# A change to a kernel

A Trainium2 kernel in raw Bass. Each change is traced through the code before it is run; then its result is given, and at the end why.

## The inputs

From the reference program:

~~~python
D_MODEL = 1024
BATCH = 1
SEQ = 256
DEPTH = 2
HEAD_DIM = 64
MIX_WIDTH = D_MODEL
FOX_HEADS = MIX_WIDTH // (4 * HEAD_DIM)
MOBA_HEADS = MIX_WIDTH // (4 * HEAD_DIM)
RWKV_HEADS = MIX_WIDTH // (2 * HEAD_DIM)
FOX_WIDTH = FOX_HEADS * HEAD_DIM
MOBA_WIDTH = MOBA_HEADS * HEAD_DIM
RWKV_WIDTH = RWKV_HEADS * HEAD_DIM
RWKV_DECAY_LORA = 64
RWKV_ICLR_LORA = 64
RWKV_GATE_LORA = 160
RWKV_GN_EPS = 64e-5
FOX_IN = 3 * FOX_WIDTH + FOX_HEADS
MOBA_IN = 3 * MOBA_WIDTH
RWKV_IN = 3 * RWKV_WIDTH + RWKV_DECAY_LORA + RWKV_ICLR_LORA + RWKV_GATE_LORA
IN_WIDTH = FOX_IN + MOBA_IN + RWKV_IN
FOX_QBLOCK = 128
MOBA_BLOCK = 256
MOBA_TOPK = 3
MOBA_QCHUNK = 32
ROPE_THETA = 500000.0
ROPE_DIM = HEAD_DIM // 4
FFN_DIM = 2816
MEM_LEN = 256
XATTN_HEADS = 4
XATTN_HEAD_DIM = 128
XATTN_WIDTH = XATTN_HEADS * XATTN_HEAD_DIM
NORM_EPS = 1e-6
CONV_WIDTH = 512
CONV_KSIZE = 3
ATTN_HEADS = 8
ATTN_WIDTH = ATTN_HEADS * HEAD_DIM
IDX_HEADS = 8
IDX_DIM = 64
INDEX_TOPK = 256
Q_BLOCK = 128
def setup_inputs(seed=0):
    out = dict(first_inputs(seed))
    for name, value in second_inputs(seed + 1).items():
        if name != "x":
            out[name + "_2"] = value
    return out
def setup_inputs(seed=0):
    import zlib
    import numpy as np
    out = dict(_drawn_inputs(seed))
    spreads = {}
    factors = {'ffn1_norm': 2.978,
     'fox_q_gain': 8.0,
     'fox_k_gain': 8.0,
     'moba_q_gain': 8.0,
     'moba_k_gain': 8.0,
     'rwkv_k_k': 4.614,
     'rwkv_ln_w': 4.202,
     'rwkv_ln_b': 3.519,
     'xattn_norm': 8.0,
     'xattn_mem_norm': 8.0,
     'xattn_q_gain': 8.0,
     'xattn_k_gain': 8.0,
     'ffn2_norm': 3.615,
     'q_norm_g_2': 29.268,
     'k_norm_g_2': 32.713,
     'norm_g_2': 2.811,
     'pool_scale_2': 8.0}
    for name, (base, spread) in spreads.items():
        noise = np.random.default_rng([zlib.crc32(name.encode()), seed]).standard_normal(out[name].shape)
        drawn = base * np.exp(spread * noise) if base else spread * noise
        out[name] = __import__('jax').numpy.asarray(drawn.astype(out[name].dtype))
    for name, factor in factors.items():
        out[name] = (out[name] * factor).astype(out[name].dtype)
    return out
~~~

## The kernel

This version passes the check below. Parts that the changes do not touch are left out, as marked.

~~~python
import numpy as np
import concourse.bass as bass
from concourse import mybir
F32 = mybir.dt.float32
F32R = mybir.dt.float32r
BF16 = mybir.dt.bfloat16
I32 = mybir.dt.int32
ACT = mybir.ActivationFunctionType
ALU = mybir.AluOpType
AX = mybir.AxisListType.X
P = 128
S = 256
NT = S // P
D = 1024
# ... lines 15 to 19 left out
HD = 64
# ... lines 21 to 26 left out
UNITS2 = 4 * PG + 3 * 4 + 8
UNITS = DEPTH * (UNITS1 + UNITS2)
STREAM = UNITS + RING
assert UNITS1 % RING == 0 and UNITS2 % RING == 0
EPS = 1e-6
GN_EPS = 64e-5
# ... lines 33 to 42 stand in the diff
R_MU = 0
R_W0, R_A0, R_KK, R_KA, R_RK, R_LW, R_LB, R_GQ, R_GK = (ZR + 512 * i for i in range(9))
R_FB = ZR + 512 * 9
R_N = R_FB + 4
PW_NORM, PW_CONV, PW_N = 0, 8, 20
Q_GQ, Q_GK, Q_PS, Q_N = 0, 512, 1024, 1536
def constants():
# ... lines 50 to 55 left out
    c["ones64"] = np.concatenate([(s // 64 == 0), (s // 64 == 1)], 1)
    c["cum"] = np.concatenate([(s + P * k) <= np.arange(S)[None, :] for k in range(NT)], 1)
    i, j = s % 64, np.arange(64)[None, :]
    c["ident64"] = i == j
    c["mask4"] = np.concatenate([i < j, i <= j, i < j, i <= j], 1)
# ... lines 61 to 67 left out
    for g, w in enumerate((2, 4, 8, 16)):
# ... lines 69 to 95 left out
    def wait(self, *toks):
        for t in toks:
            if t is None:
                continue
            if isinstance(t, (list, tuple)):
                self.wait(*t)
            elif not isinstance(t.val, int):
                self.e.wait_ge(t.sem, t.val)
            elif self.seen.get(id(t.sem), 0) < t.val:
                self.seen[id(t.sem)] = t.val
                self.e.wait_ge(t.sem, t.val)
# ... lines 107 to 110 left out
class Program:
    def __init__(self, nc, a):
# ... lines 113 to 119 left out
        self.ev = {n: nc.alloc_semaphore(n) for n in
                   ("silu", "h_ready", "h_turned", "ht_hi", "ht_lo", "z_act", "z_dve")}
# ... lines 122 to 131 left out
        self.AHI, self.ALO = sb("a_hi", [P, 8, S], F32R), sb("a_lo", [P, 8, S], F32R)
# ... lines 133 to 139 left out
        self.top = 0
        self.PS = nc.alloc_psum_tensor("ps", [P, 8 * 512], F32)
# ... lines 142 to 147 left out
    def V(self, method, *args, after=(), **kw):
        self.dve.wait(self.last_v, *after)
        self.last_v = self.dve.done(method(*args, **kw))
        return self.last_v
    def A(self, out, in_, func, after=(), **kw):
        self.act.wait(*after)
        return self.act.done(self.act.e.activation(out, in_, func, **kw))
    def bank(self, b, n=512, nb=1):
        return self.PS[:, b * 512:b * 512 + (n if nb == 1 else nb * 512)]
    def mem(self, *shape):
        n = int(np.prod(shape))
        v = self.arena[:, self.top:self.top + n]
        self.top += n
        assert self.top <= self.arena_n, (self.top, self.arena_n)
# ... lines 162 to 168 left out
    def event(self, name, val):
        return Token(self.ev[name], val)
    def split_next(self):
        m = self.unit + AHEAD
        i = m % RING
        n = self.scope + m
        use = self.scope_use + m // RING
        self.act.e.wait_ge(self.s_load[i], use * 16 + 16)
        self.act.e.wait_ge(self.s_mm, n + 1)
        self.act.e.activation(self.whi[i][:, :, :], self.raw[i][:, :, :], ACT.Copy).then_inc(self.s_hi, 1)
# ... lines 179 to 192 stand in the diff
            mm(out, a_h, hi[:, kk, 0:w], start=start, stop=False, skip_group_check=True)
            mm(out, a_h, lo[:, kk, 0:w], start=False, stop=False, skip_group_check=True)
            last = mm(out, a_l, hi[:, kk, 0:w], start=False, stop=True, skip_group_check=True)
        last.then_inc(self.s_mm, 1)
        self.unit += 1
        return Token(self.s_mm, n + (RING + 1))
    def gemm(self, *args, **kw):
        return self.drain(self.gemm_steps(*args, **kw))
    def drain(self, steps):
        while True:
            try:
# ... lines 204 to 215 stand in the diff
        self.dve.wait(tok)
        t = self.dve.done(self.dve.e.tensor_scalar(out, ss, 1.0 / n, eps, ALU.mult, ALU.add))
        return self.power(out, t)
    def power(self, x, tok):
        self.pool.wait(tok)
        half = self.minus_half[:, 0:x.shape[1]]
        return self.pool.done(self.pool.e.tensor_tensor(x, x, half, ALU.pow))
    def turn(self, cols, banks, gain=None, kt0=0, ready=None):
        toks, left = [None] * kt0, {}
        for k, src in enumerate(cols):
            b = banks[k % len(banks)]
            self.pe.wait(ready[k] if isinstance(ready, list) else ready, left.get(b))
            for t in range(NT):
                ins = self.pe.e.transpose(self.bank(b)[:, t * P:(t + 1) * P], src[t], self.c("ident"))
            tp = self.pe.done(ins)
            self.act.wait(tp)
            ps = self.bank(b, S)
            scale = gain[:, k:k + 1] if gain is not None else 1.0
            th = self.act.done(self.act.e.activation(self.AHI[:, kt0 + k, :], ps, ACT.Copy, scale=scale))
            self.dve.wait(th)
            if gain is None:
                ins = self.dve.e.tensor_tensor(self.ALO[:, kt0 + k, :], ps, self.AHI[:, kt0 + k, :].bitcast(F32),
                                               ALU.subtract)
            else:
                ins = self.dve.e.scalar_tensor_tensor(self.ALO[:, kt0 + k, :], ps, scale,
                                                      self.AHI[:, kt0 + k, :].bitcast(F32), ALU.mult, ALU.subtract)
            left[b] = self.dve.done(ins)
            toks.append(left[b])
        return toks
    def norm_turn(self, src, gain, banks, halves, slot=0, junk=None):
        toks = self.turn([[src[:, t, k * P:(k + 1) * P] for t in range(NT)] for k in range(8)], banks, gain,
                         ready=[halves[k // 4] for k in range(8)])
        rs, ss = (self.SM[:, o:o + NT] for o in (72 + 4 * slot, 74 + 4 * slot))
        ta = None
        for t in range(NT):
            out = self.XN[:, t, :] if junk is None else junk
            ta = self.A(out, src[:, t, :], ACT.Square, after=[*halves, ta], accum_out=ss[:, t:t + 1])
# ... lines 253 to 255 left out
    def add_half(self, h, banks, scale, tok):
        self.dve.wait(tok)
        for t in range(NT):
            x = self.X[:, t, h * 512:(h + 1) * 512]
            ins = self.dve.e.scalar_tensor_tensor(x, self.bank(banks[t]), scale, x, ALU.mult, ALU.add)
        return self.dve.done(ins)
    def project(self, nk, toks, after=()):
        halves = []
        for h in range(2):
            tok = self.gemm([2 * h, 2 * h + 1], nk, toks=toks, after=after)
            halves.append(self.add_half(h, [2 * h, 2 * h + 1], 1.0, tok))
        return halves
    def ffn_in(self, j, toks=None):
        after = [] if toks else [self.event("h_ready", 2 * j)]
        for u in range(4):
            need = [toks[2 * u + 1]] if toks else []
            jobs = [(self.bank(4 + t), kk, 2 * u + kk, t, u == 0 and kk == 0) for kk in range(2) for t in range(NT)]
            tok = self.products(jobs, self.AHI, self.ALO, after=[*need, *(after if u == 0 else ())])
# ... lines 274 to 276 left out
        for t in range(NT):
            self.act.wait(tok)
            self.act.e.activation(self.SG[:, t, :], self.bank(4 + t, 256), ACT.Silu,
                                  scale=self.rs[0][t]).then_inc(self.ev["silu"], 1)
            self.dve.wait(self.event("silu", 2 * j + (t + 1)))
            self.dve.e.scalar_tensor_tensor(self.H[:, t, :], self.bank(4 + t)[:, 256:512], self.rs[0][t],
                                            self.SG[:, t, :], ALU.mult, ALU.mult).then_inc(self.ev["h_ready"], 1)
    def ffn_turn(self, j, first=False):
        self.pe.wait(self.event("h_ready", 2 * j + 2))
        if not first:
            self.pe.wait(self.event("ht_lo", 2 * j))
        for kk in range(2):
            for t in range(NT):
                ins = self.pe.e.transpose(self.bank(6 + kk)[:, t * P:(t + 1) * P],
                                          self.H[:, t, kk * P:(kk + 1) * P], self.c("ident"))
            ins.then_inc(self.ev["h_turned"], 1)
        for kk in range(2):
            self.act.wait(self.event("h_turned", 2 * j + (kk + 1)))
            self.act.e.activation(self.HHI[:, kk, :], self.bank(6 + kk, S), ACT.Copy).then_inc(self.ev["ht_hi"], 1)
            self.dve.wait(self.event("ht_hi", 2 * j + (kk + 1)))
            self.dve.e.tensor_tensor(self.HLO[:, kk, :], self.bank(6 + kk, S), self.HHI[:, kk, :].bitcast(F32),
                                     ALU.subtract).then_inc(self.ev["ht_lo"], 1)
    def ffn_out(self, j):
        toks = []
        for h in range(2):
            jobs = [(self.bank(2 * t + h), kk, kk, t, False) for kk in range(2) for t in range(NT)]
            toks.append(self.products(jobs, self.HHI, self.HLO,
                                      after=[self.event("ht_lo", 2 * j + 2)] if h == 0 else ()))
        return toks
    def loop(self, count, per, body):
        for e in self.engines:
            e.seen = {}
        outer, outer_use, n0, counts = self.scope, self.scope_use, self.unit, [e.n for e in self.engines]
        assert per % RING == 0
        with self.nc.Fori(0, count, engines=self.compute) as i:
            self.scope, self.scope_use = outer + i * per, outer_use + i * (per // RING)
            body(i)
            assert self.unit == n0 + per and counts == [e.n for e in self.engines]
        self.scope, self.scope_use, self.unit = outer, outer_use, n0 + count * per
        for e in self.engines:
            e.seen = {}
    def ffn(self, gain, jb, halves):
        toks = self.norm_turn(self.X, gain, [6, 7, 0, 1, 2, 3], halves)
# ... lines 320 to 324 left out
        self.ffn_turn(jb, first=jb == 0)
        def body(i):
            for u in range(2):
                j = i * 2 + (jb + 1 + u)
                self.ffn_in(j)
                self.ffn_out(j - 1)
                self.ffn_turn(j)
# ... lines 332 to 364 stand in the diff
            now = min(clocks, key=lambda c: (c[0], c[1]))
            try:
                now[0] += next(now[2]) * pace[now[1]]
            except StopIteration:
                clocks.remove(now)
    def head_norm(self, x, nh, hd, tmp, sm, ready, gain=None):
        e = self.dve
        e.wait(ready)
# ... lines 373 to 384 left out
    def rope(self, x, nh, half, cos, sin, tmp, ready):
        e = self.dve
        e.wait(ready)
        x1, x2 = x[:, :, 0:half], x[:, :, half:2 * half]
        cb, sb = (a.unsqueeze(1).to_broadcast([P, nh, half]) for a in (cos, sin))
# ... lines 390 to 392 left out
        e.e.tensor_tensor(v[:, 2], x2, cb, ALU.mult)
        t = e.done(e.e.tensor_tensor(x1, x1, cb, ALU.mult))
# ... lines 395 to 397 left out
    def turn_plain(self, dst, src, n, b, ready, gain=None, free=None, on=None):
        self.pe.wait(ready, free)
# ... lines 400 to 405 left out
        if e is self.act:
            return e.done(e.e.activation(dst, v, ACT.Copy, scale=gain if gain is not None else 1.0))
        if gain is not None:
            return e.done(e.e.tensor_scalar(dst, v, gain, None, ALU.mult))
        return e.done(e.e.tensor_copy(dst, v))
    def softmax_pv(self, nh, hd, SB, nk, v_of, out, PT, tok, free, banks_t, bank_o, res, small=32):
        dve, act, pe = self.dve, self.act, self.pe
        mx, sm = self.SM[:, small:small + nh], self.SM[:, small + 16:small + 16 + nh]
        dve.wait(tok)
# ... lines 415 to 425 left out
        nkt = nk // P
        per = 4
        todo = [(h, k) for h in range(nh) for k in range(nkt)]
        left, ready = {}, {}
        for g in range(0, len(todo), per):
            b = banks_t[(g // per) % len(banks_t)]
            part = todo[g:g + per]
            pe.wait(te[part[-1][0]], left.get(b), free)
            for n, (h, k) in enumerate(part):
# ... lines 435 to 438 left out
            dst = PT[:, g * P:(g + len(part)) * P]
            if e is act:
                left[b] = act.done(act.e.activation(dst, self.bank(b, len(part) * P), ACT.Copy))
            else:
                left[b] = dve.done(dve.e.tensor_copy(dst, self.bank(b, len(part) * P)))
            for h, k in part:
                ready[h, k] = left[b]
            yield 0.8
        for h in range(nh):
            for k in range(nkt):
                pe.wait(ready[h, k])
                n = todo.index((h, k))
                ins = pe.e.matmul(self.bank(bank_o)[:, h * hd:(h + 1) * hd], PT[:, n * P:(n + 1) * P], v_of(h, k),
# ... lines 452 to 459 left out
        res[:] = [self.last_v, tp]
        yield 0.8
    def load(self, name, dst, src):
        assert name not in self.loaded
        self.loaded[name] = True
        self.nc.scalar.dma_start(dst, src).then_inc(self.dma[name], 16)
        return Token(self.dma[name], self.layer_no * 16 + (self.dma_base[name] + 16))
    def attention(self, par, rows, t_z, banks):
        Z = self.Z
        act, pe = self.act, self.pe
        v = self.dve.e
        even, odd, bt = banks
        QT, KT, SB, PT = self.mem(2, S), self.mem(2, S), self.mem(4, S), self.mem(8 * P)
        for t_ in range(NT):
            self.last_v = yield from self.head_norm(Z[:, t_, ZQ:ZQ + 1024], 16, HD, SB.rearrange("p h k -> p (h k)"),
                                                    self.SM[:, 112:128], [self.last_v, t_z, par],
# ... lines 476 to 487 left out
        self.V(v.scalar_tensor_tensor, LF, f, 0.0, ab, ALU.min, ALU.subtract, after=[t])
# ... lines 489 to 508 left out
        free = None
        for fox in (True, False):
# ... lines 511 to 525 left out
            for qt in range(NT):
                nk = P * (qt + 1)
                qs = slice(qt * P, (qt + 1) * P)
                pe.wait(tq, t_lf, free, self.last_v)
# ... lines 530 to 544 left out
                for g in range(2):
                    ps = self.bank((even, odd)[g]).rearrange("p (s k) -> p s k", s=2)
                    dst = SB[:, g::2, :]
# ... lines 548 to 553 left out
                res = []
# ... lines 555 to 558 left out
    def rwkv(self, par, rows, lora, t_z, banks, base):
        Z, act, pe = self.Z, self.act, self.pe
        v = self.dve.e
        B0, B1, B2, B3, B4 = banks
        side_top, self.top = self.top, base
# ... lines 564 to 572 left out
        self.top = side_top
# ... lines 574 to 581 left out
        act.wait(t_z)
# ... lines 583 to 590 left out
        pool.wait(*shifted, par, t_z)
# ... lines 592 to 597 left out
        self.V(v.tensor_tensor, ZS, ZS, zt, ALU.subtract, after=[*shifted, par])
# ... lines 599 to 606 left out
        for t_ in range(NT):
# ... lines 608 to 708 left out
            ready = [self.last_v, self.last_v]
            xb, tb = (B1, B3), (B2, B4)
            for lv in range(1, 6):
                tx = []
                for g in range(2):
                    pe.wait(ready[g])
# ... lines 715 to 722 left out
                ready = []
# ... lines 724 to 784 left out
            later = self.group_norm(r, val, rows, GN, MU, sm3, bonus[t_], G[t_], [t_y, t_g])
        for _ in later:
            yield 1.5
    def group_norm(self, r, val, rows, tmp, MU, ss, bonus, gate, ready):
# ... lines 789 to 791 left out
        self.V(v.tensor_reduce, MU, h3(r), AX, ALU.add, after=ready)
# ... lines 793 to 802 left out
        self.V(v.tensor_tensor, h3(r), h3(r), bc(ss), ALU.mult, after=[t])
        yield
        self.V(v.tensor_tensor, r, r, rows[:, R_LW:R_LW + 512], ALU.mult)
        yield
        self.V(v.tensor_tensor, r, r, rows[:, R_LB:R_LB + 512], ALU.add)
# ... lines 808 to 811 left out
    def memory_kv(self, par, banks):
# ... lines 813 to 815 left out
        MEM = self.arena[:, self.top - 2048:self.top].rearrange("p (t d) -> p t d", t=NT)
        kt = self.KT.rearrange("p h k -> p (h k)")
# ... lines 818 to 821 left out
        toks = self.norm_turn(MEM, pv[:, PV_MEM:PV_MEM + 8], banks, [t_mem, t_mem], slot=1, junk=kt)
        rs = self.rs[1]
        yield 6
        b = banks[:2]
        tok = yield from self.gemm_steps(b, 8, toks=toks, after=[toks])
        t_k = [self.A(K[:, t, :], self.bank(b[t]), ACT.Copy, after=[tok, self.t_rs[1]], scale=rs[t])
               for t in range(NT)][-1]
        tok = yield from self.gemm_steps(b, 8, after=[t_k])
        self.t_v = [self.A(VV[:, t, :], self.bank(b[t]), ACT.Copy, after=[tok], scale=rs[t]) for t in range(NT)][-1]
        self.t_kt = []
        tmp, sm = self.Z[:, 0, ZK:ZK + 512], self.SM[:, 116:120]
        for t_ in range(NT):
            self.last_v = t = yield from self.head_norm(K[:, t_, :], 4, P, tmp, sm, [t_k, self.last_v])
            yield 1
            self.t_kt.append(self.turn_plain(self.KT[:, :, t_ * P:(t_ + 1) * P], K[:, t_, :], 4, banks[2], t,
                                             gain=pv[:, PV_XK:PV_XK + 1], free=self.t_kt[-1:]))
    def cross_attention(self, halves):
        mark = self.top
        pe, v, pv = self.pe, self.dve.e, self.PV
        Q = O = self.mem(NT, 512)
        QT = self.mem(4, S)
        buffers = [(self.mem(512), self.mem(4, S), self.mem(8 * P)) for _ in range(NT)]
        assert self.top <= mark + RWKV_WORDS
        toks = self.norm_turn(self.X, pv[:, PV_X:PV_X + 8], [4, 5, 6, 7], halves)
        tok = self.gemm([0, 1], 8, toks=toks)
        t_q = [self.A(Q[:, t, :], self.bank(t), ACT.Copy, after=[tok, self.t_rs[0]], scale=self.rs[0][t])
               for t in range(NT)]
        def tile(t):
            tmp, SB, PT = buffers[t]
            tn = yield from self.head_norm(Q[:, t, :], 4, P, tmp, self.SM[:, 4 * t:4 * t + 4],
                                           [t_q[t], *toks, self.last_v])
# ... lines 853 to 865 left out
            yield from self.softmax_pv(4, P, SB, S, lambda h, k: self.VV[:, k, h * P:(h + 1) * P], O[:, t, :], PT,
                                       ts, [self.t_v, ts], [2 + t, 4 + 2 * t], t, [], small=32 + 4 * t)
        self.weave(tile(0), tile(1))
        toks = self.turn([[O[:, t, k * P:(k + 1) * P] for t in range(NT)] for k in range(4)], [4, 5, 6, 7],
                         ready=self.last_v)
        self.top = mark
        return self.project(4, toks, after=[self.last_v])
    def block1(self):
        a = self.a
        self.top = 0
        self.XN, self.H, self.SG = self.mem(NT, D), self.mem(NT, 256), self.mem(NT, 256)
        rows, self.LORA, pv, self.Z = self.mem(R_N), self.mem(3, 512), self.mem(48), self.mem(NT, ZN)
        self.PV = pv
        fixed = self.top
# ... lines 880 to 889 stand in the diff
            self.t_turned = self.turn(sources(ZQ), [2], ready=(self.t_att, self.t_kt))
            yield 3
            yield from self.gemm_steps([0, 1], 4, toks=self.t_turned, after=[self.t_v])
        def layer(l):
            par = self.load("d_par", pv[:, 0:PV_N], a["pv1"][bass.ds(l, 1)].rearrange("a p n -> p (a n)"))
            t_rows = self.load("d_rows", rows, a["rows1"][bass.ds(l, 1)].rearrange("a b n -> (a b) n").to_broadcast(
                [P, R_N]))
# ... lines 897 to 903 stand in the diff
            rec = self.rwkv(t_rows, rows, lora, [*t_z, *toks], [3, 4, 5, 6, 7], fixed)
            self.weave(rec, side(par, t_rows, toks, fixed + RWKV_WORDS),
                       pace=(1.0, 1.25))
            self.gemm([2, 3], 4, toks=self.t_turned, after=[self.t_kt, self.t_turned])
            toks = self.turn(sources(0), [4, 5, 6, 7], kt0=4, ready=(self.t_rwkv,))
            halves = []
            for h in range(2):
                tok = self.gemm([2 * h, 2 * h + 1], 4, kt0=4, toks=toks, first=False)
                halves.append(self.add_half(h, [2 * h, 2 * h + 1], 1.0, tok))
            self.top = fixed
            halves = self.cross_attention(halves)
            self.ffn(pv[:, PV_FFN2:PV_FFN2 + 8], NJ, halves)
        self.layers(UNITS1, layer)
    def layers(self, per, layer):
# ... lines 918 to 921 left out
        assert hi - lo + 1 == len(sems)
        with self.nc.Fori(0, DEPTH, engines=self.compute) as l:
# ... lines 924 to 931 left out
            assert self.unit == per, (self.unit, per)
# ... lines 933 to 939 left out
    def block2(self):
# ... lines 941 to 943 left out
        self.top = 0
        self.XN = self.mem(NT, D)
        Pm, rows, PW, pv, band = self.mem(NT, PN), self.mem(Q_N), self.mem(4, P), self.mem(24), self.mem(4, NT, S)
        rest = self.top
        t_band = self.load_band(band)
        def col(t, name, n=512, skip=0):
            return Pm[:, t, PC[name] + skip:PC[name] + skip + n]
        def by_feature(t, name):
            return col(t, name, 1024).rearrange("p (k s) -> p k s", k=4)
        merged = [col(t, "mg", D) for t in range(NT)]
        ZT, BG, CV = by_feature(0, "cx"), by_feature(1, "cx"), by_feature(0, "cb")
        POT = col(1, "mg", 1024, 2 * D).rearrange("p (k s) -> p k s", k=4)
        def conv_and_pool(ready, par, t_rows, t_pw, b):
            left = None
            for g2 in range(2):
                pe.wait(ready["pu"], t_band, left)
                for g in range(2 * g2, 2 * g2 + 2):
                    for s in range(NT):
                        ins = pe.e.matmul(self.bank(b)[:, (g % 2) * S:(g % 2 + 1) * S],
                                          col(s, "pu")[:, g * P:(g + 1) * P], band[:, g, s, :], start=s == 0,
                                          stop=s == 1, skip_group_check=True)
                tp = pe.done(ins)
                left = self.A(POT[:, 2 * g2:2 * g2 + 2, :], self.bank(b).rearrange("p (k s) -> p k s", k=2), ACT.Copy,
                              after=[tp])
            yield 4
            for t in range(NT):
                pe.wait(left, t_pw)
                for g in range(4):
                    ins = pe.e.matmul(self.bank(b)[:, g * P:(g + 1) * P], POT[:, g, t * P:(t + 1) * P], PW[:, g, :],
                                      start=True, stop=True, skip_group_check=True)
                tp = pe.done(ins)
                left = self.V(v.tensor_tensor, col(t, "pu"), self.bank(b), rows[:, Q_PS:Q_PS + 512], ALU.mult,
                              after=[tp, t_rows, *ready["pg"]])
                self.t_pool = self.V(v.tensor_tensor, col(t, "pu"), col(t, "pu"), col(t, "pg"), ALU.mult)
                yield 1.5
            yield 0
            t_in = []
            for t in range(NT):
                self.V(v.tensor_tensor, col(t, "cc"), col(t, "cc"), col(t, "cx"), ALU.mult, after=[ready["cg"]])
                t_in = self.V(v.tensor_tensor, col(t, "cb"), col(t, "cb"), col(t, "cg"), ALU.mult)
            yield 2
            for dst, src in ((ZT, "cc"), (BG, "cb")):
                for t in range(NT):
                    left = self.turn_plain(dst[:, :, t * P:(t + 1) * P], col(t, src), 4, b, [t_in, left])
                    yield 1.5
            for k in range(4):
                w = [pv[:, PW_CONV + 3 * k + j:PW_CONV + 3 * k + j + 1] for j in range(3)]
                self.V(v.tensor_scalar, CV[:, k, :], ZT[:, k, :], w[2], None, ALU.mult, after=[left, par])
                for j in (1, 2):
                    y = CV[:, k, j:]
                    self.V(v.scalar_tensor_tensor, y, ZT[:, k, 0:S - j], w[2 - j], y, ALU.mult, ALU.add)
# ... lines 995 to 1011 stand in the diff
            left = ready["mg"]
            for h in range(2):
                tok = yield from self.gemm_steps([0, 1], 4, toks=[t1] * 4, after=[left])
# ... lines 1015 to 1022 stand in the diff
            self.t_side = left
        def layer(l):
            par = self.load("d_par", pv[:, 0:PW_N], a["pv2"][bass.ds(l, 1)].rearrange("a p n -> p (a n)"))
            t_rows = self.load("d_rows", rows, a["rows2"][bass.ds(l, 1)].rearrange("a b n -> (a b) n").to_broadcast(
# ... lines 1027 to 1047 stand in the diff
    def merge(self, merged, col, branch, h, banks, tok):
        v = self.dve.e
        for t in range(NT):
            g = col(t, "mg", 512, branch * D + h * 512)
            last = self.V(v.tensor_tensor, g, self.bank(banks[t]), g, ALU.mult, after=[tok])
            if branch:
                m = merged[t][:, h * 512:(h + 1) * 512]
                last = self.V(v.tensor_tensor, m, m, g, ALU.add)
        return last
    def load_band(self, band):
        self.nc.gpsimd.dma_start(band.rearrange("p g s t -> p (g s t)"), self.a["band"]).then_inc(self.s_tables, 16)
        return Token(self.s_tables, 32 + 16)
# ... lines 1060 to 1066 stand in the diff
        score, M2, SC = self.mem(S), self.mem(S), self.SM[:, 128:384]
        tmp = SB.rearrange("p a b -> p (a b)")
        IK2 = self.SM[:, 384:512]
        sm = self.SM[:, 0:16]
        cos, sin = (self.c(n).rearrange("p (t d) -> p t d", t=NT) for n in ("cos2", "sin2"))
        tq = []
        h8 = lambda x: x.rearrange("p (h d) -> p h d", h=8)
        for t in range(NT):
            t1 = self.rope(h8(col(t, "iq")), 8, 32, cos[:, t, :], sin[:, t, :], tmp, [self.last_v, t_p])
            self.last_v = t1
            yield 2
            tq.append(self.turn_plain(IQT[:, :, t * P:(t + 1) * P], col(t, "iq"), 4, s_banks[0], t1, free=tq[-1:]))
            ik = col(t, "ik", 64)
            t1 = self.rope(ik.unsqueeze(1), 1, 32, cos[:, t, :], sin[:, t, :], tmp, [self.last_v])
            self.last_v = t1
            for c in range(2):
                t1 = self.V(v.tensor_copy, IK2[:, c * 64:(c + 1) * 64], ik, after=tq)
            yield 1.5
            tq.append(self.turn_plain(IKT[:, t * P:(t + 1) * P].unsqueeze(1), IK2, 1, s_banks[1], t1))
        for t in range(NT):
            x = col(t, "q", 1024)
            t1 = yield from self.head_norm(x, 16, HD, tmp[:, 0:1024], sm, [self.last_v, t_rows],
                                           rows[:, Q_GQ:Q_GQ + 1024])
            t1 = self.rope(x.rearrange("p (h d) -> p h d", h=16), 16, 32, cos[:, t, :], sin[:, t, :], tmp,
                           [t1, self.last_v])
            self.last_v = t1
            yield 6
            for name, dst, b in (("q", QT, s_banks[2]), ("k", KT, s_banks[3])):
                tq.append(self.turn_plain(dst[:, :, t * P:(t + 1) * P], col(t, name), 4, b, t1, free=tq[-2:]))
            yield 1
        free = None
        last = t1
        def scores(A, B):
            pe.wait(tq, free, last)
            for h in range(8):
                bk, slot, po = s_banks[2 * (h // 4) + h % 2], (h // 2) % 2, HD * (h % 2)
                ins = pe.e.matmul(self.bank(bk)[:, slot * S:slot * S + nk], A[po:po + HD, h // 2, qs],
                                  B(h)[po:po + HD, 0:nk], start=True, stop=True, skip_group_check=True)
            return pe.done(ins)
        for qt in range(NT):
            nk = P * (qt + 1)
            qs = slice(qt * P, (qt + 1) * P)
            tp = scores(IQT, lambda h: IKT)
            yield 2
            act.wait(free, last)
            for n, bk in enumerate(s_banks):
                h0 = 4 * (n // 2) + n % 2
                t1 = self.A(SB[:, h0:h0 + 3:2, 0:nk], self.bank(bk).rearrange("p (s k) -> p s k", s=2)[:, :, 0:nk],
                            ACT.Relu, after=[tp], scale=HD ** -0.5)
            iw = col(qt, "iw", 8)
            sc = score[:, 0:nk]
            self.V(v.tensor_scalar, sc, SB[:, 0, 0:nk], iw[:, 0:1], None, ALU.mult, after=[t1])
            for h in range(1, 8):
                self.V(v.scalar_tensor_tensor, sc, SB[:, h, 0:nk], iw[:, h:h + 1], sc, ALU.mult, ALU.add)
            yield 4
            self.V(v.tensor_scalar, sc, sc, 8 ** -0.5, None, ALU.mult)
            self.V(v.tensor_tensor, sc[:, nk - P:nk], sc[:, nk - P:nk], self.c("causal"), ALU.add)
            top8 = self.SM[:, 104:112]
            work = [sc, SC[:, 0:nk]]
# ... lines 1126 to 1129 left out
            m2 = M2[:, 0:nk]
            self.V(v.tensor_scalar, m2, sc, -2e38, NEG, ALU.is_gt, ALU.mult)
            t_m = self.V(v.tensor_tensor, m2[:, nk - P:nk], m2[:, nk - P:nk], self.c("causal"), ALU.add)
            last = t1
            tp = scores(QT, lambda h: KT[:, h // 2, :])
            yield 2
            for n, bk in enumerate(s_banks):
                h0 = 4 * (n // 2) + n % 2
                t1 = self.V(v.scalar_tensor_tensor, SB[:, h0:h0 + 3:2, 0:nk],
                            self.bank(bk).rearrange("p (s k) -> p s k", s=2)[:, :, 0:nk], HD ** -0.5,
                            m2.unsqueeze(1).to_broadcast([P, 2, nk]), ALU.mult, ALU.add, after=[tp, t_m])
# ... lines 1141 to 1148 stand in the diff
        n = COFF["ident"][1]
        assert COFF["ident"][0] == 0
        nc.scalar.dma_start(self.C[:, 0:n], a["consts"][:, 0:n]).then_inc(self.s_start, 16)
        x = a["x"].rearrange("(t p) d -> p t d", p=P)
        nc.sync.dma_start(self.X[:, 0, :], x[:, 0, :]).then_inc(self.s_start, 16)
# ... lines 1154 to 1180 left out
        nc.vector.drain().then_inc(self.s_out, 1)
# ... lines 1182 to 1184 left out
def two_pi_parts():
    rest, parts = 2 * np.pi, []
    for bits in (2.0 ** 6, 2.0 ** 17):
        parts.append(float(np.floor(rest * bits) / bits))
        rest -= parts[-1]
    return parts + [float(np.float32(rest))]
TWO_PI = two_pi_parts()
PI_IN = float(np.nextafter(np.float32(np.pi), np.float32(0)))
def units(w, cols=None):
    k, n = w.shape
    pad = -n % 512
    if pad:
        w = np.concatenate([w, np.zeros((k, pad), w.dtype)], 1)
    return w.reshape(k // 256, 2, P, (n + pad) // 512, 512).transpose(3, 0, 2, 1, 4).reshape(-1, P, 1024)
def ffn_units(w_in, w_out):
    both = np.stack([w_in[:, :FFN].reshape(D, NJ, 256), w_in[:, FFN:].reshape(D, NJ, 256)], 2)
    both = both.reshape(4, 2, P, NJ, 512).transpose(3, 0, 2, 1, 4).reshape(NJ, 4, P, 1024)
    out = w_out.reshape(NJ, 2, P, 2, 512).transpose(0, 3, 2, 1, 4).reshape(NJ, 2, P, 1024)
    seq = [both[0]]
    for j in range(1, NJ):
        seq += [both[j], out[j - 1]]
    return np.concatenate(seq + [out[NJ - 1]])
def kernel(**inputs):
    import concourse.bacc as bacc
    from concourse.bass_utils import run_bass_kernel_spmd as run
    n = {k: np.asarray(v) for k, v in inputs.items()}
    seq, pv1, rows1, lora, pv2, rows2, poolw = [], [], [], [], [], [], []
    for l in range(DEPTH):
        w = n["mix_w_in"][l]
        f0, m0, r0 = 0, 772, 1540
        w = np.concatenate([w[:, r0:], w[:, 0:256], w[:, m0:m0 + 256], w[:, 256:512], w[:, m0 + 256:m0 + 512],
                            w[:, 512:768], w[:, m0 + 512:m0 + 768], w[:, 768:772]], 1)
        w_o = n["mix_w_out"][l]
        w_o = units(np.concatenate([w_o[:256], w_o[768:], w_o[256:768]]))
        seq += [ffn_units(n["ffn1_w_in"][l], n["ffn1_w_out"][l]), units(w), units(n["xattn_w_kv"][l]),
                w_o[[0, 1, 4, 5, 2, 3, 6, 7]], units(n["xattn_w_q"][l]), units(n["xattn_w_out"][l]),
                ffn_units(n["ffn2_w_in"][l], n["ffn2_w_out"][l])]
        pv1.append(np.concatenate([n[k][l].reshape(8, P).T for k in
# ... lines 1223 to 1225 left out
        rows1.append(np.concatenate([n["rwkv_mu"][l], n["rwkv_w0"][l], n["rwkv_a0"][l], n["rwkv_k_k"][l],
                                     n["rwkv_k_a"][l], n["rwkv_r_k"][l].reshape(-1), n["rwkv_ln_w"][l],
                                     n["rwkv_ln_b"][l], *four("fox_q_gain"), *four("moba_q_gain"),
                                     *four("fox_k_gain"), *four("moba_k_gain"), n["fox_f_bias"][l]])[None])
        g2 = n["rwkv_g2"][l]
        lora.append(np.stack([np.concatenate([n["rwkv_w2"][l], n["rwkv_a2"][l]]), g2[:P],
                              np.concatenate([g2[P:], np.zeros((P - 32, 512), g2.dtype)])]))
# ... lines 1233 to 1240 stand in the diff
                                   n["conv_w_2"][l].reshape(3, 4, P).transpose(2, 1, 0).reshape(P, 12)], 1))
        rows2.append(np.concatenate([np.tile(n["q_norm_g_2"][l], 8), np.tile(n["k_norm_g_2"][l], 8),
                                     n["pool_scale_2"][l]])[None])
        poolw.append(n["pool_w_2"][l])
    stream = np.concatenate(seq + [np.zeros((RING, P, 1024), np.float32)])
    assert stream.shape[0] == STREAM, (stream.shape, STREAM)
    arrays = {"stream": stream, "pv1": np.stack(pv1), "rows1": np.stack(rows1), "lora": np.stack(lora),
              "pv2": np.stack(pv2), "rows2": np.stack(rows2), "poolw": np.stack(poolw),
              "consts": np.concatenate([v for k, v in CONST.items() if k != "band"], 1), "band": CONST["band"],
# ... lines 1250 to 1258 left out
~~~

## The check

Each version is built for the chip and then run in the instruction-level simulator with its race detector on. The run must end, and the outputs must be finite and agree with the reference within bounds. A version can fail by a data race, a semaphore race, a deadlock, NaN or inf, wrong values, a read of memory that it has not written, or a refusal by the build. The simulator fills memory that was never written with NaN and refuses most reads of bytes that still belong to an earlier tile. The race detector takes semaphore waits and drains, with what follows from them, as order. Queue order serves between TensorE's matmuls and transposes, except in the row-tile case below; on another engine it does not order a compute instruction's write after an earlier compute instruction's read, whatever the distance. It also counts as data races, when nothing orders them, two engines on one PSUM bank and 32-partition quadrant, reads included; two matmuls from different row tiles of one tiling mode into one bank and quadrant; and two Pool instructions in which different Q7 cores both read or both write the same 16 partitions, the cores being counted from each operand's start partition. A wait on an engine's compute instruction covers its earlier compute instructions. Most reads of SBUF or PSUM bytes last written under another tensor's name are refused, padding included.

## Change 1, to the kernel above

~~~diff
--- before.py
+++ after.py
@@ -33,10 +33,10 @@
 NEG = -1e30
 TAKEN = -3e38
 ZQ, ZK, ZV, ZF, ZN = ZR, ZR + 512, ZR + 1024, ZR + 1536, ZR + 1540
-PC = {n: 512 * i for i, n in enumerate(["q", "k", "v", "iq", "ik"])}
+PC = {n: 512 * i for i, n in enumerate(["pu", "q", "k", "v", "iq", "ik"])}
 PC["iw"] = PC["ik"] + 64
 P2 = PC["iw"] + 8
-PC.update({n: P2 + 512 * i for i, n in enumerate(["pu", "pg", "cb", "cc", "cx", "cg", "ag", "mg"])})
+PC.update({n: P2 + 512 * i for i, n in enumerate(["pg", "cb", "cc", "cx", "cg", "ag", "mg"])})
 PN = PC["mg"] + 3 * D
 RWKV_WORDS = 2560 + 3 * 512 + 2048 + 2 * 512
 PV_FFN1, PV_MIX, PV_X, PV_MEM, PV_FFN2, PV_XQ, PV_XK, PV_N = 0, 8, 16, 24, 32, 40, 41, 42
@@ -179,14 +179,16 @@
         self.dve.e.wait_ge(self.s_hi, n + 1)
         self.dve.e.tensor_tensor(self.wlo[i][:, :, :], self.raw[i][:, :, :], self.whi[i][:, :, :].bitcast(F32),
                                  ALU.subtract).then_inc(self.s_lo, 1)
-    def products(self, jobs, ahi, alo, after=()):
+    def products(self, jobs, ahi, alo, after=(), late=()):
         self.split_next()
         i = self.unit % RING
         n = self.scope + self.unit
         self.pe.wait(*after)
         self.pe.e.wait_ge(self.s_lo, n + (RING + 1))
         hi, lo = self.whi[i], self.wlo[i]
-        for out, kk, kt, t, start in jobs:
+        for n_job, (out, kk, kt, t, start) in enumerate(jobs):
+            if n_job == 1:
+                self.pe.wait(*late)
             w = out.shape[1]
             a_h, a_l = ahi[:, kt, t * P:(t + 1) * P], alo[:, kt, t * P:(t + 1) * P]
             mm = self.pe.e.matmul
@@ -204,12 +206,13 @@
                 next(steps)
             except StopIteration as end:
                 return end.value
-    def gemm_steps(self, banks, nk, kt0=0, width=512, toks=None, after=(), first=True):
+    def gemm_steps(self, banks, nk, kt0=0, width=512, toks=None, after=(), first=True, late=()):
         for u in range(nk // 2):
             need = [toks[kt0 + 2 * u + 1]] if toks else []
             jobs = [(self.bank(banks[t], width), kk, kt0 + 2 * u + kk, t, first and u == 0 and kk == 0)
                     for kk in range(2) for t in range(NT)]
-            tok = self.products(jobs, self.AHI, self.ALO, after=[*need, *(after if u == 0 else ())])
+            tok = self.products(jobs, self.AHI, self.ALO, after=[*need, *(after if u == 0 else ())],
+                                late=late if u == 0 else ())
             yield 2.6
         return tok
     def rstd(self, out, ss, n, eps, tok):
@@ -332,33 +335,42 @@
         self.loop((NJ - 1) // 2, 12, body)
         toks = self.ffn_out(jb + NJ - 1)
         return [self.add_half(h, [h, 2 + h], 0.5, toks[h]) for h in range(2)]
-    def column_group(self, dst, g, col, width, banks, before, toks=(), func=None):
-        tok = yield from self.gemm_steps(
-            banks, 8, width=width, after=[*toks, self.event("z_act", before + 2), self.event("z_dve", before + 2)])
+    def column_group(self, dst, g, col, width, banks, after, late=(), toks=None, func=None):
+        tok = yield from self.gemm_steps(banks, 8, width=width, toks=toks, after=after, late=late)
         cols = slice(col, col + width) if isinstance(col, int) else bass.ds(col, width)
         self.act.wait(tok)
         self.act.e.activation(dst[:, 0, cols], self.bank(banks[0], width), func or ACT.Copy,
                               scale=self.rs[0][0]).then_inc(self.ev["z_act"], 1)
         if func is None:
-            self.dve.wait(tok)
+            self.dve.wait(tok, self.event("z_dve", g + 2))
             self.dve.e.tensor_scalar(dst[:, 1, cols], self.bank(banks[1], width), self.rs[0][1], None,
                                      ALU.mult).then_inc(self.ev["z_dve"], 1)
         else:
+            self.act.wait(self.event("z_dve", g + 2))
             self.act.e.activation(dst[:, 1, cols], self.bank(banks[1], width), func,
                                   scale=self.rs[0][1]).then_inc(self.ev["z_dve"], 1)
         return [self.event("z_act", g + 3), self.event("z_dve", g + 3)]
-    def column_loop(self, dst, count, toks):
+    def column_start(self, dst, toks, ready):
         for e, n in ((self.act, "z_act"), (self.dve, "z_dve")):
             e.e.sem_inc(self.ev[n], 2)
-        self.pe.wait(toks)
         self.act.wait(self.t_rs[0])
         self.dve.wait(self.t_rs[0])
+        self.drain(self.column_group(dst, 0, 0, 512, [2, 3], [ready], toks=toks))
+        self.pe.wait(toks)
         def body(i):
             for u in range(2):
-                g = i * 2 + u
-                self.drain(self.column_group(dst, g, g * 512, 512, [2 * u, 2 * u + 1], g - 1))
-        self.loop(count, 8, body)
-        return [self.event("z_act", 2 * count + 2), self.event("z_dve", 2 * count + 2)]
+                g = i * 2 + (u + 1)
+                after = [self.event("z_act", g + 1), self.event("z_dve", g + 1)]
+                self.drain(self.column_group(dst, g, g * 512, 512, [2 * u, 2 * u + 1], after))
+        self.loop(2, 8, body)
+        return [self.event("z_act", 5 + 2), self.event("z_dve", 5 + 2)]
+    def column_rest(self, dst, g, col, width, first=False, func=None):
+        banks = [(2 * g + t) % 3 for t in range(NT)]
+        if first:
+            after, late = [self.event("z_act", g + 2), self.event("z_dve", g + 2)], ()
+        else:
+            after, late = [self.event("z_dve", g + 1)], [self.event("z_act", g + 2)]
+        return self.column_group(dst, g, col, width, banks, after, late, func=func)
     def weave(self, *threads, pace=(1.0, 1.0)):
         clocks = [[0.0, n, t] for n, t in enumerate(threads)]
         while clocks:
@@ -880,10 +892,8 @@
         def sources(first):
             return [[self.Z[:, t, first + k * P:first + (k + 1) * P] for t in range(NT)] for k in range(4)]
         def side(par, t_rows, toks, mark):
-            widths = [512, 512, ZN - 6 * 512]
-            for n, w in enumerate(widths):
-                g = 4 + n
-                t_z = yield from self.column_group(self.Z, g, 512 * g, w, [0, 1], g)
+            for g, w in ((5, 512), (6, ZN - 6 * 512)):
+                t_z = yield from self.column_rest(self.Z, g, 512 * g, w, first=g == 5)
             yield from self.attention(t_rows, rows, t_z, [0, 1, 2])
             self.top = mark
             yield from self.memory_kv(par, [0, 1, 2])
@@ -897,7 +907,7 @@
             lora = self.load("d_lora", self.LORA, a["lora"][bass.ds(l, 1)].rearrange("a k p n -> p (a k) n"))
             halves = self.ffn(pv[:, PV_FFN1:PV_FFN1 + 8], 0, [par, par])
             toks = self.norm_turn(self.X, pv[:, PV_MIX:PV_MIX + 8], [4, 5, 6, 7], halves)
-            t_z = self.column_loop(self.Z, 2, [*halves, *toks])
+            t_z = self.column_start(self.Z, toks, halves)
             for e in self.engines:
                 e.wait(Token(self.s_tables, 32))
             self.top = fixed + RWKV_WORDS
@@ -995,17 +1005,16 @@
             self.t_conv = self.V(v.tensor_tensor, CV, CV, BG, ALU.mult)
             self.t_branch = left
             yield 3
-        def side(toks, par, t_rows, t_pw):
+        def side(t_pu, par, t_rows, t_pw):
             silu = {"pg", "cg", "ag"}
-            ready = {}
-            extras = conv_and_pool(ready, par, t_rows, t_pw, 2)
-            names = ["pu", "pg", "cb", "cc", "cx", "cg", "ag"] + ["mg"] * 6
+            ready = {"pu": t_pu}
+            extras = conv_and_pool(ready, par, t_rows, t_pw, 3)
+            names = ["pg", "cb", "cc", "cx", "cg", "ag"] + ["mg"] * 6
             for n, name in enumerate(names):
-                g = 5 + n
+                g = 6 + n
                 func = ACT.Silu if name in silu else ACT.Sigmoid if name == "mg" else None
-                ready[name] = yield from self.column_group(Pm, g, P2 + 512 * n, 512, [0, 1], g, func=func)
-                if n:
-                    yield next(extras, 0)
+                ready[name] = yield from self.column_rest(Pm, g, P2 + 512 * n, 512, func=func)
+                yield next(extras, 0)
             t1 = self.A(self.AHI[:, 0:4, :], CV, ACT.Copy, after=[self.t_conv, *ready["mg"]])
             t1 = self.V(v.tensor_tensor, self.ALO[:, 0:4, :], CV, self.AHI[:, 0:4, :].bitcast(F32), ALU.subtract,
                         after=[t1])
@@ -1015,8 +1024,14 @@
                 left = self.merge(merged, col, 0, h, [0, 1], tok)
                 yield 0
             toks = self.turn([[col(t, "pu")[:, k * P:(k + 1) * P] for t in range(NT)] for k in range(4)],
-                             [2], kt0=4, ready=(self.t_pool, self.t_branch))
+                             [3], kt0=4, ready=(self.t_pool, self.t_branch))
             yield 3
+            assert self.t_sparse
+            for t in range(NT):
+                t1 = self.V(v.tensor_tensor, col(t, "q"), col(t, "q"), col(t, "ag"), ALU.mult,
+                            after=[self.t_sparse, ready["ag"]])
+            self.t_turned = self.turn([[col(t, "q")[:, k * P:(k + 1) * P] for t in range(NT)] for k in range(4)],
+                                      [6, 7], ready=t1)
             for h in range(2):
                 tok = yield from self.gemm_steps([0, 1], 4, kt0=4, toks=toks, after=[left])
                 left = self.merge(merged, col, 2, h, [0, 1], tok)
@@ -1027,21 +1042,17 @@
                 [P, Q_N]))
             t_pw = self.load("d_lora", PW, a["poolw"][bass.ds(l, 1)].rearrange("a g p n -> p (a g) n"))
             toks = self.norm_turn(self.X, pv[:, PW_NORM:PW_NORM + 8], [4, 5, 6, 7], [par, par])
-            self.column_loop(Pm, 2, toks)
-            t_q = self.drain(self.column_group(Pm, 4, PC["ik"], 72, [0, 1], 4))
-            self.top = rest
-            self.weave(self.sparse_attention(Pm, col, rows, t_rows, [*t_q, *toks], [3, 4, 5, 6, 7]),
-                       side(toks, par, t_rows, t_pw), pace=(1.8, 1.0))
-            for t in range(NT):
-                t1 = self.V(v.tensor_tensor, col(t, "q"), col(t, "q"), col(t, "ag"), ALU.mult, after=[self.t_side])
-            toks = self.turn([[col(t, "q")[:, k * P:(k + 1) * P] for t in range(NT)] for k in range(4)],
-                             [4, 5, 6, 7], ready=t1)
+            t_pu = self.column_start(Pm, toks, par)
+            t_q = self.drain(self.column_rest(Pm, 5, PC["ik"], 72, first=True))
+            self.top, self.t_sparse = rest, None
+            self.weave(self.sparse_attention(Pm, col, rows, t_rows, [*t_q, *toks], [4, 5, 6, 7]),
+                       side(t_pu, par, t_rows, t_pw), pace=(1.8, 1.0))
             ready = []
             for h in range(2):
-                banks = [2 * h, 2 * h + 1]
-                tok = self.gemm(banks, 4, toks=toks, after=[t1])
+                banks = [2 + 2 * h, 3 + 2 * h]
+                tok = self.gemm(banks, 4, toks=self.t_turned, after=[self.t_turned])
                 ready += [self.merge(merged, col, 1, h, banks, tok)] * 4
-            toks = self.turn([[merged[t][:, k * P:(k + 1) * P] for t in range(NT)] for k in range(8)], [4, 5, 6, 7],
+            toks = self.turn([[merged[t][:, k * P:(k + 1) * P] for t in range(NT)] for k in range(8)], [6, 7, 0, 1],
                              ready=ready)
             self.project(8, toks, after=[ready[-1]])
         self.layers(UNITS2, layer)
@@ -1060,7 +1071,7 @@
     def sparse_attention(self, Pm, col, rows, t_rows, t_p, banks):
         dve, act, pe = self.dve, self.act, self.pe
         v = self.dve.e
-        bt, s_banks = banks[0], banks[1:]
+        s_banks = banks
         xn = self.XN.rearrange("p a b -> p (a b)")
         QT, KT = (xn[:, i * 1024:(i + 1) * 1024].rearrange("p (h k) -> p h k", h=4) for i in range(2))
         IQT, IKT, SB, PT = self.mem(4, S), self.mem(S), self.mem(8, S), self.mem(16 * P)
@@ -1141,8 +1152,9 @@
             yield 2
             res = []
             yield from self.softmax_pv(8, HD, SB[:, :, 0:nk], nk, lambda h, k: col(k, "v")[:, h * HD:(h + 1) * HD],
-                                       col(qt, "q"), PT, t1, [free, t1], [bt, *s_banks[1:]], s_banks[0], res)
+                                       col(qt, "q"), PT, t1, [free, t1], s_banks[1:], s_banks[0], res)
             last, free = res
+        self.t_sparse = last
     def build(self):
         nc, a = self.nc, self.a
         self.POS = nc.alloc_sbuf_tensor("positions", [P, NT], I32)[:, :]
@@ -1233,8 +1245,9 @@
     for l in range(DEPTH):
         w = n["w_in_2"][l]
         q0, i0, p0, c0 = 2048, 4608, 4680, 0
-        rest = np.concatenate([w[:, p0:p0 + 1024], w[:, c0:q0], w[:, q0 + 1536:q0 + 2048], w[:, p0 + 1024:]], 1)
-        seq += [units(np.concatenate([w[:, q0:q0 + 1536], w[:, i0 - 512:i0]], 1)), units(w[:, i0:p0]), units(rest),
+        rest = np.concatenate([w[:, p0 + 512:p0 + 1024], w[:, c0:q0], w[:, q0 + 1536:q0 + 2048], w[:, p0 + 1024:]], 1)
+        start = np.concatenate([w[:, p0:p0 + 512], w[:, q0:q0 + 1536], w[:, i0 - 512:i0]], 1)
+        seq += [units(start), units(w[:, i0:p0]), units(rest),
                 units(n["w_out_conv_2"][l]), units(n["w_out_pool_2"][l]), units(n["w_out_attn_2"][l]),
                 units(n["w_o_2"][l])]
         pv2.append(np.concatenate([n["norm_g_2"][l].reshape(8, P).T,
~~~

### Trace

1. Hunks in the diff's order.
   - `PC`: "pu" moves to column 0 of `Pm`; `P2` moves too.
   - `products` and `gemm_steps`: new `late` wait before job 1.
   - `column_group`: waits become parameters; `z_dve` waits are added on DVE and ACT.
   - `column_start`: group 0 outside the loop on banks 2,3, then two trips of two groups.
   - `column_rest`: rotates banks 0,1,2.
   - `block1` `side`: groups 5 and 6 only.
   - `block2` `side`: extras on bank 3, the `q*ag` product and its turn on banks 6,7 inside the weave, `assert self.t_sparse`.
   - `block2` `layer`: output gemms on banks [2,3],[4,5]; the merged turn on `[6, 7, 0, 1]`, then `project`.
   - `sparse_attention`: no `bt`; softmax turns on banks 5,6,7; `t_sparse` set at its end.
   - Host: weight columns reordered.

2. Layout. New `PC`: pu 0, q 512, k 1024, v 1536, iq 2048, ik 2560, iw 2624, `P2` = 2632, mg = 2632 + 6*512 = 5704. Before: `P2` = 2120 and mg = 2120 + 7*512 = 5704. `PN` is unchanged. `start` is pu, q, k, v, iq, five 512-wide groups. `rest` is pg, then 2048 columns for cb, cc, cx, cg, then ag, then mg, the order of `names`. `col(t,"q",1024)` still spans q and k. This closes.

3. Semaphore values in `column_start`. `sem_inc(…, 2)` sets both events to 2, and group g leaves them at g+3. Group 0 uses banks 2,3 after `ready` and `toks[1]`. In block 1 `ready` is `halves`, the last readers of banks 0 to 3. Loop groups wait for g+1, which is group g-2 done: g=1 waits 2 (banks 0,1), g=2 waits 3 (group 0, banks 2,3), g=3 waits 4, g=4 waits 5. From g=2 on, each matches the last user of its banks. The return value 7 is group 4 done. This closes.

4. Does the three-bank rotation protect each bank? g=5 gives [1,2] and waits 7 on both events. g=6 gives [0,1]: bank 0 was group 3's and is already covered; bank 1 was group 5's tile 0, and `late` is `z_act` 8, group 5's value. g=7 gives [2,0]: bank 2 was group 5's tile 1, `z_dve` 8 = g+1; bank 0 was group 6's tile 0, `z_act` 9 = g+2. In general, tile 0 takes group g-2's tile 1 bank, and tile 1 takes group g-1's tile 0 bank. Jobs run kk outer, t inner, so job 0 is tile 0 and the wait at `n_job == 1` precedes the first write to tile 1's bank. At the last group, g=17 gives [1,2] by the same rule.

5. Can `z_dve` race, since DVE and ACT both increment it? Each increment of group g is preceded by a wait for `z_dve` g+2, which is group g-1's value, on the engine that issues it. Every wait names something issued earlier, so no cycle forms.

6. Extras. They now advance after every name: pg does the band matmuls, cb and cc the two pool tiles, cx the empty yield, cg the `t_in` products with `ready["cg"]` just set, ag and three mg steps the turns, and the fourth mg step the convolution. There are ten segments for twelve names, so `t_conv` and `t_branch` exist. `POT` lies in the last mg third, written as mg only at n=10 and 11, after its PE reads. Bank 3's last reader, group 4 tile 1, is covered by `t_pu` (7).

7. Is `t_sparse` set when the assert runs? The side's clock there is 12*10.4 for the groups, 18 for extras, 10.4 for two gemms and 3, about 156. Sparse steps count at 1.8, but yields in `head_norm`, the top-k lines and part of `softmax_pv` are left out. The sum cannot be formed, so it stays open and is not a finding.

8. `q*ag` and its turn. The V waits on `t_sparse` and `ready["ag"]`. Banks 6,7 were softmax transposes, whose copies PE waited for by `ready[h, k]` before the PV matmuls. `AHI[:, 0:4]` was last read by the convolution gemms, earlier on PE than these transposes, and ACT waits on `tp`. The attention gemms on [2,3] and [4,5] have `after=[self.t_turned]`; bank 3 was released through `toks[7]` in the pool gemm, bank 4 through `t_sparse`, bank 2 through `ready["mg"]`. These close.

9. The merged turn now runs on `[6, 7, 0, 1]`. With k = 0..7 the banks are 6,7,0,1,6,7,0,1, so bank 0 holds k=2 and k=6, and bank 1 holds k=3 and k=7. Entry is safe: the merge tokens in `ready` come after the pool merges that read banks 0,1. The last transposes wait only for `left.get(b)`: k=6 for `toks[2]`, k=7 for `toks[3]`. ACT then reads bank 0 for `AHI[:, 6, :]` and DVE reads it again for `ALO[:, 6, :]`, giving `toks[6]`.

10. What holds the next writer of bank 0? `self.project(8, toks, after=[ready[-1]])` with h=0 calls `self.gemm([2 * h, 2 * h + 1], …)`, banks 0 and 1. Its first unit has `need = [toks[kt0 + 2 * u + 1]]` = `toks[1]`, and `after` is `ready[-1]`, the branch-1 merge, which precedes the turn. Job 0 then writes bank 0 with start=True. PE has waited for tokens up to `toks[3]`, not `toks[6]` or `toks[7]`; `late` is empty.

11. Could the `s_lo` wait cover it? `split_next` prepares `m = self.unit + AHEAD`, so with a positive `AHEAD` the split for this first unit was queued on DVE during an earlier product, before the turn's DVE reads. Its increment says nothing about k=6. `AHEAD`'s value is left out, but the name and the indexing by `m` show a lead; only zero would close the gap. `memory_kv` shows the same situation guarded: its turn shares banks with the following gemm, and it passes `after=[toks]`.

12. So a matmul may write bank 0 while ACT or DVE still reads the k=6 transpose. PE queue order orders only the PE writes. The Trainium skill's PSUM page says TensorE against a reader in one bank and quadrant collides without arbitration. Bank 1 with k=7 is the same. The former `[4, 5, 6, 7]` was disjoint from `project`'s banks.

13. Ranking. The unordered access between the merged turn's last evacuations and `project`'s first matmuls occurs in every block-2 layer. The assert of step 7 could stop the build earlier but rests on unseen yields. The forecast is a data race on PSUM banks 0 and 1.

Verdict before the run: it fails with a data race (chance of passing: 7 in 100).

### Result

The version failed with a data race.

~~~text
PsumBankConflict: PSUM bank conflict (core 0): Activation READ(ps) and the earlier PE WRITE(ps) both use PSUM bank 0, partitions 0-31, and nothing orders them: the earlier instruction is PE instruction #7929 and engine Activation is only synchronized with PE instructions through #7912.
Prior Instruction I-8149 :  PE Matmult out=[dt.float32@ps_set:[[4096, 128], [1, 512]]] in=[dt.float32r@whi1_set:[[1024, 128], [1, 512]], dt.float32r@a_lo_set+512:[[2048, 128], [1, 128]]] start_tensor_calc=False stop_tensor_calc=True tile_size=(128, 128) tile_position=(0, 0) 
Current Instruction I-8097 : ACT Activation wait:S[done_pe]>=51 out=[dt.float32r@a_hi_set+1536:[[2048, 128], [1, 256]]] in=[dt.float32@ps_set:[[4096, 128], [1, 256]], 0, 1, 0] func=ActivationFunctionType.Copy  update:S[done_act]++1
~~~

## Trying a fix

Steps 9 and 10 found it: `a_hi_set+1536` is `AHI[:, 6, :]`, read by Activation from bank 0; PE #7929, with `a_lo_set+512`, is `project`'s second unit there. PE must wait for the whole merged turn before its first output job.

~~~diff
--- before.py
+++ after.py
@@ -1055,5 +1055,5 @@
             toks = self.turn([[merged[t][:, k * P:(k + 1) * P] for t in range(NT)] for k in range(8)], [6, 7, 0, 1],
                              ready=ready)
-            self.project(8, toks, after=[ready[-1]])
+            self.project(8, toks, after=[ready[-1], toks])
         self.layers(UNITS2, layer)
     def merge(self, merged, col, branch, h, banks, tok):
~~~

`Engine.wait` opens nested lists, so the first unit now waits for `toks[6]` and `toks[7]`, whose DVE reads follow the ACT reads of banks 0 and 1. All eight transposes precede the wait in PE order, so no cycle forms. No counts or space change. The other bank handovers trace as covered; what remains is a fault in left-out `layers` lines or in the second layer, hidden until now. Passing is likely. Chance of passing: 88 in 100.

The patched version passed the check.

The run confirms that the added wait for `toks` leaves no reported fault; the patched version was not run on a chip. The patch cures the race and gives up the overlap of `project`'s first units with the turn's last evacuations. Against "must wait for the whole merged turn": a bank list disjoint from `project`'s banks 0 to 3 is another place to mend. Its entries for k = 0 to 3 should also avoid banks 4 and 5, as `[6, 7]` does, because their `ready` is only the first attention merge while the second may still read those banks. Against "All eight transposes": there are 16, two for each k.

## Why change 1 failed

The deciding rule is the check's, and the Trainium skill's PSUM page agrees: two engines on one bank and quadrant need an order between them. Before the change, `[4, 5, 6, 7]` shared no bank with `project`'s 0 to 3, so its wait for the operand tokens was enough. A chip could give wrong results: the page reports collisions as errors with wrong data, and the matmul can overwrite the transpose before it is copied (not run on a chip).

The trace in hindsight. Steps 9 and 10 decided it, and they hold. Step 11 rested on `AHEAD`, whose value is left out; the message confirms that no order came through the split wait, for the ACT read it names. Step 7 left the assert open, since unseen yields entered the sum; the failing version reached the simulator, so `assert self.t_sparse` held. The patched version keeps that assert, the three-bank rotation of step 4 and the bank list `[6, 7, 0, 1]` unchanged.

To carry over. When a turn's PSUM bank list changes, compare it with the banks used before and after it, and check that the first write to each shared bank is ordered after that bank's last evacuation. A wait for the operand token alone need not give that order.
